# A change to a kernel

A Trainium2 kernel in raw Bass. Each change is traced through the code before it is run; then its result is given, and at the end why.

## The inputs

From the reference program:

~~~python
D_MODEL = 1024
BATCH = 1
SEQ = 256
DEPTH = 2
DEC_BATCH = 8
DEC_SEQ = 4
PAST_LEN = 1024
PAGE_SIZE = 128
N_EVEN = (DEPTH + 1) // 2
N_ODD = DEPTH // 2
EPS = 1e-6
D_A = D_MODEL // 2
CONV_A_WIDTH = 31
GDN_HEADS = 4
GDN_DK = 128
GDN_DV = 128
GDN_CONV = 4
GDN_CHUNK = 64
QKV_W = GDN_HEADS * (2 * GDN_DK + GDN_DV)
IN_AB = 2 * D_A + QKV_W + GDN_HEADS * GDN_DV + 2 * GDN_HEADS
C_PATTERNS = ((128, 1), (512, 4), (2048, 16))
N_GROUPS = len(C_PATTERNS)
C_HEADS = 8
C_HD = D_MODEL // C_HEADS
ROT_DIM = C_HD // 4
ROPE_THETA = 500000.0
ATT_BLOCK = 128
IN_C = 3 * N_GROUPS * C_HEADS * C_HD
PEER_HEADS = 8
N_KEYS = 128
N_EXPERTS = N_KEYS * N_KEYS
PEER_TOPK = 16
PEER_DKEY = 128
PEER_HALF = PEER_DKEY // 2
PEER_BLOCK = 128
PLE_DIM = 256
kernel_name = 'hybrid_conv_delta_dilated_peer_decode_step'
~~~

The reference program's inputs, by name, type and shape:

~~~text
x_prompt: float32 [1, 256, 1024]
x_sample: float32 [8, 4, 1024]
state_conv_a: float32 [1, 8, 30, 512]
state_conv_qkv: float32 [1, 8, 3, 1536]
state_delta: float32 [1, 8, 4, 128, 128]
cache_kv_w128: float32 [1, 8, 128, 2, 8, 128]
cache_kv_w512: float32 [1, 8, 512, 2, 8, 128]
cache_kv_w2048: float32 [1, 8, 1024, 2, 8, 128]
p_prompt: float32 [2, 1, 256, 256]
p_sample: float32 [2, 8, 4, 256]
norm_mix: float32 [2, 1024]
norm_ffn: float32 [2, 1024]
norm_ple: float32 [2, 1024]
norm_final: float32 [1024]
w_in_ab: float32 [1, 1024, 3080]
conv_a_w: float32 [1, 31, 512]
conv_a_b: float32 [1, 512]
ln_a_g: float32 [1, 512]
ln_a_b: float32 [1, 512]
conv_qkv_w: float32 [1, 4, 1536]
a_log: float32 [1, 4]
dt_bias: float32 [1, 4]
gdn_norm_g: float32 [1, 128]
w_out_ab: float32 [1, 1024, 1024]
w_in_c: float32 [1, 1024, 9216]
w_out_c: float32 [1, 1024, 1024]
peer_wq: float32 [2, 1024, 1024]
peer_keys: float32 [2, 8, 2, 128, 64]
peer_u: float32 [2, 16384, 1024]
peer_v: float32 [2, 16384, 1024]
ple_gate: float32 [2, 1024, 1024]
ple_proj: float32 [2, 256, 1024]
~~~

## The kernel

This version passes the check below. Parts that the changes do not touch are left out, as marked.

~~~python
from contextlib import ExitStack
from itertools import chain
import numpy as np
import concourse.bass as bass
from concourse import mybir
F32 = mybir.dt.float32
U32 = mybir.dt.uint32
ALU = mybir.AluOpType
ACT = mybir.ActivationFunctionType
AX_X = mybir.AxisListType.X
D = 1024
KC = D // 128
SEQ, DEC_B, DEC_T = 256, 8, 4
PAST = 1024
NS = DEC_B * DEC_T
NTOK = SEQ + NS
TILES = ((0, 128), (128, 128), (256, NS))
DEPTH = 2
EPS = 1e-6
D_A = 512
CAW = 31
GH, GD = 4, 128
CQW = 4
QKV_W = 1536
IN_AB = 2 * D_A + QKV_W + GH * GD + 2 * GH
CHUNK = 64
PATTERNS = ((128, 1), (512, 4), (2048, 16))
NG, CH, HD = 3, 8, 128
# ... lines 29 to 97 left out
        for gi, (win, dil) in enumerate(PATTERNS):
# ... lines 99 to 112 left out
def first_norm_phase(nc, K, T, hT, ahead):
    x, xs, h, hs, ident = K["x"], K["xs"], K["h"], K["hs"], K["ident"]
    with ExitStack() as ctx:
        P = Phase(nc, ctx, "n0")
        gain, gain_s, four = P.sb("gain", [128, D]), P.sb("gain_s", [128, 256]), P.sb("four", [128, 128])
# ... lines 118 to 125 left out
        with nc.Block() as block:
            @block.sync
            def _(sp):
# ... lines 129 to 134 left out
                sp.dma_start(gain[:], broadcast_rows(T["norm_mix"][0:1, :], D)).then_inc(gain_in, 16)
# ... lines 136 to 139 left out
            def _(pool):
                pool.dma_start(four[:], T["c_four"]).then_inc(four_in, 16)
                pool.dma_start(ident[:], T["c_ident"]).then_inc(ident_in, 16)
            @block.vector
            def _(dve):
# ... lines 145 to 150 left out
                V.tensor_tensor_reduce(out=hs[:], in0=xs[:], in1=xs[:], scale=1.0, scalar=0.0, op0=ALU.mult,
                                       op1=ALU.add, accum_out=st[:, 2, 0:1]).then_inc(part_ready, 1)
# ... lines 153 to 182 left out
            def _(act):
                act.wait_ge(x_in[1], 16)
                nc.scalar.activation(h[:, 1, :], x[:, 1, :], ACT.Square, accum_out=st[:, 1, 0:1]).then_inc(square_done, 1)
                act.wait_ge(mean_ready, 1)
                nc.scalar.activation(st[:, :, 2:3], st[:, :, 1:2], ACT.Sqrt).then_inc(root_ready, 1)
                act.wait_ge(cols_ready, 1)
                nc.scalar.activation(hT[:, :, 0:128], pt[0][:].rearrange("q (k c) -> q k c", k=KC), ACT.Copy)
                act.wait_ge(cols_ready, 3)
                for half in range(2):
                    nc.scalar.activation(hT[:].rearrange("p (j e) n -> p e j n", e=2)[:, half, :, SEQ:],
                                         pt[2][:, half * 128:half * 128 + 128].rearrange("p (j n) -> p j n", j=4),
                                         ACT.Copy)
QC = [4, 5, 6, 7, 0, 1, 2, 3, 8, 9, 10, 11]
AB_COLUMNS = [4, 0, 5, 1, 6, 2, 7, 3] + [8 + n for n in QC] + [20, 21, 22, 23]
def conv_delta_phase(nc, K, T, wring, w_in, w_out_in, mixT, rolls):
    x, h, hT, ident = K["x"], K["h"], K["hT"], K["ident"]
    JOBS_A = [(kind, c) for c in range(4) for kind in ("gate", "value")]
# ... lines 200 to 205 stand in the diff
        def __init__(self, lanes):
            self.heads = [[next(lane), i, lane] for i, lane in enumerate(lanes)]
        def run(self, limit=None):
            while self.heads:
                first = min(self.heads, key=lambda e: e[:2])
                if limit is not None and first[0] >= limit:
                    return
                first[0] = next(first[2], None)
                if first[0] is None:
                    self.heads.remove(first)
    with ExitStack() as ctx:
        P = Phase(nc, ctx, "mix0")
        conv = P.sb("conv", [128, 12, NTOK])
# ... lines 219 to 221 left out
        sqr = early[:, 0:4 * NTOK].rearrange("p (h n) -> p h n", h=4)
        sq, hist = P.sb("sample_q", [128, 12, DEC_B, CQW - 1 + DEC_T]), P.sb("hist_q", [128, 12, DEC_B, CQW - 1])
        last_q, last_a = P.sb("last_q", [128, 12, 3 + DEC_B * 3]), P.sb("last_a", [128, 4, 30 + DEC_B * DEC_T])
        wq, wa = P.sb("taps_q", [128, 12, CQW]), P.sb("taps_a", [128, 4, 34])
# ... lines 226 to 228 left out
        ones, win, scale8, rs = (P.sb("ones", [128, 128]), P.sb("window", [128, 15]), P.sb("head_scale", [8, 1]),
                                 P.sb("roots", [8, NTOK]))
        mean = sig[:, 0, :]
        ca = mixT[:, 0:4, :]
        flat_h = h[:].rearrange("p a b -> p (a b)")
        tail_q, tail_a = flat_h[0:27, 0:1536], flat_h[0:62, 1536:2048]
        vm = flat_h[:, 2048:3072].rearrange("p (b n) -> p b n", b=DEC_B)
        cst, own = P.sb("masks", [128, 1280]), P.sb("owner", [128, DEC_B])
        wab = P.sb("w_ab", [128, KC, 8])
        gate_rows, gn = P.sb("gate_rows", [128, 2, 3, 4]), P.sb("norm_gain", [128, 1])
        S0 = P.sb("S_sample", [128, DEC_B, 4, 128])
        ab, gt = P.sb("ab", [128, 3, 8]), P.sb("g_tmp", [128, 3, 4])
# ... lines 241 to 253 left out
        kd, kd_s = P.sb("k_decay", [128, 2, 4, 128]), P.sb("k_decay_s", [128, 128])
        qe = P.sb("q_exp", [128, 2, 4, 128])
        qz, wz = P.sb("q_wide_s", [128, DEC_B, 4, 32]), P.sb("w_wide_s", [128, DEC_B, 4, 32])
        M = conv[:].rearrange("p c n -> p (c n)")[:, 0:1536].rearrange("p (m h n) -> p m h n", m=3, h=GH)
        S = P.sb("S", [128, 4, 4, 128])
        u_s, vs, os_ = P.sb("u_s", [128, 128]), P.sb("v_new_s", [128, 128]), P.sb("o_s", [128, 128])
        og = conv[:].rearrange("p c n -> p (c n)")[:, 1536:1536 + 4 * NTOK].rearrange("p (h n) -> p h n", h=GH)
        banks = P.ps("banks", [128, 4096])
        bank = [banks[:, i * 512:(i + 1) * 512] for i in range(8)]
        heads = [b.rearrange("q (h c) -> q h c", h=4) for b in bank]
        low = [b[:, 0:256].rearrange("q (h c) -> q h c", h=4) for b in bank]
        high = [b[:, 256:512].rearrange("q (h c) -> q h c", h=4) for b in bank]
# ... lines 266 to 273 left out
        dve_steps, act_steps, pool_steps, stored = (P.sem(n) for n in ("dve_steps", "act_steps", "pool_steps", "stored"))
# ... lines 275 to 278 left out
        padded, last_q_ready, tail_q_ready, tail_q_out, last_a_ready, tail_a_ready, tail_a_out = (
            P.sem(n) for n in ("padded", "last_q_ready", "tail_q_ready", "tail_q_out", "last_a_ready", "tail_a_ready",
                               "tail_a_out"))
        samples_done, moved = P.sem("samples_done"), P.sem("moved")
        sig_done, glu_done, gate_done, ca_ready, mean_ready, centred, spare_ready, var_ready, ln_args, ln_root, ya_ready, ya_done = (
            P.sem(n) for n in ("sig_done", "glu_done", "gate_done", "ca_ready", "mean_ready", "centred", "spare_ready",
# ... lines 285 to 290 left out
        p_ready, p_copied, xx_ready, xx_done, k_rows, rk_done, v_rows, rv_done, solved, uw_done = (
            per_tile(n) for n in ("p_ready", "p_copied", "xx_ready", "xx_done", "k_rows", "rk_done", "v_rows", "rv_done",
                                  "solved", "uw_done"))
        cleared, qz_done, wS_ready, vs_done, os_ready, os_copied, oT_ready, vm_done, s_update, s_added = (
            P.sem(n) for n in ("cleared", "qz_done", "wS_ready", "vs_done", "os_ready", "os_copied", "oT_ready",
                               "vm_done", "s_update", "s_added"))
        state_ready, state_out, m_ready, m_done, q_ready, q_done = (
            P.sem(n) for n in ("state_ready", "state_out", "m_ready", "m_done", "q_ready", "q_done"))
        o_part, o_ready, sqr_done, sqr_s_done, og_done, og_s_done = (
            P.sem(n) for n in ("o_part", "o_ready", "sqr_done", "sqr_s_done", "og_done", "og_s_done"))
        osum_ready, oargs_done, oroot_done, orecip_done, owide_ready = (
            P.sem(n) for n in ("osum_ready", "oargs_done", "oroot_done", "orecip_done", "owide_ready"))
        acc_of = lambda j: bank[6 + j % 2][:, 0:NTOK]
        wpiece = wring[:].rearrange("p c k n -> p (c k n)").rearrange("p (s k n) -> p s k n", s=4, k=KC)
        spare = lambda c: (sig if c < 2 else sqs)[:, c % 2, :]
        half = lambda c: slice(c * CHUNK, (c + 1) * CHUNK)
        chunk_of = lambda n: (n // 2, half(n % 2))
        by_sample = lambda ap: ap.rearrange("p (h b t) -> p h b t", h=GH, b=DEC_B)
        PART = (slice(0, 128), slice(128, NTOK))
# ... lines 310 to 313 left out
        with nc.Block() as block:
            @block.sync
            def _(sp):
# ... lines 317 to 328 left out
                sp.dma_start(win[:], T["c_window"]).then_inc(delta_in, 16)
                sp.dma_start(scale8[:], T["c_head_scale"]).then_inc(delta_in, 16)
                sp.dma_start(gn[:], T["gdn_norm_g"].rearrange("a n -> n a")).then_inc(delta_in, 16)
                sp.dma_start(wa[:], T["taps_a"]).then_inc(a_in, 16)
# ... lines 333 to 335 left out
                for s in range(4, 12):
                    sp.wait_ge(col_ready, 2 * (s - 3))
                    sp.dma_start(wpiece[:, s % 4], T["w_ab"][:, s]).then_inc(w_in[s % 4], 16)
                    if s == 9:
                        sp.dma_start(S0[:].rearrange("p b h n -> p (b h n)"), T["state_rows"]).then_inc(state_in, 16)
                    roll(1)
# ... lines 342 to 348 stand in the diff
                def column(j):
                    s = j // 2
                    if j % 2 == 0:
                        pe.wait_ge(w_in[s % 4], 16 * (s // 4 + 1))
                    if j >= 2:
                        kind, c = JOBS_A[j - 2]
                        pe.wait_ge({"gate": sig_done, "value": glu_done, "qkv": z_ready, "out": gate_done}[kind], c + 1)
# ... lines 356 to 380 left out
                def tile(t):
# ... lines 382 to 400 left out
                    last.then_inc(k_rows[t], 1)
                    for lev in range(6):
                        if lev == 2:
# ... lines 404 to 408 left out
                            last.then_inc(v_rows[t], 1)
# ... lines 410 to 443 left out
                def samples():
# ... lines 445 to 457 left out
                    mm(a[:, 0:128], Lm_s[:, 0, :], ident[:], start=True, stop=True).then_inc(p_ready[2], 1)
# ... lines 459 to 464 left out
                    last.then_inc(k_rows[2], 1)
# ... lines 466 to 479 left out
                    for bb in range(DEC_B):
                        for hd in range(GH):
                            last = mm(b[32 * hd:32 * hd + 32, 128:256], wz[:, bb, hd, :], S0[:, bb, hd, :],
                                      start=(bb == 0), stop=(bb == DEC_B - 1))
                    last.then_inc(wS_ready, 1)
                    yield 22.3
                    pe.wait_ge(vs_done, 1)
                    pe.wait_ge(qz_done, 1)
                    for bb in range(DEC_B):
# ... lines 489 to 512 stand in the diff
                            key += 0.5
# ... lines 514 to 547 stand in the diff
                        last = mm(heads[to][:, hd, :], kd[r, t, hd, :], R[r, t, hd, 0, :], start=(hd == 0),
                                  stop=(n == 0 and hd == GH - 1))
                    return last
                def move(n, to):
                    t, r = chunk_of(n)
                    for hd in range(GH):
                        last = mm(heads[to][:, hd, :], R[r, t, hd, 1, :], kd[r, t, hd, :], start=True, stop=True)
                    last.then_inc(m_ready, 1)
                def carry(n, to):
                    for hd in range(GH):
                        last = mm(heads[to][:, hd, :], M[:, n - 1, hd, :], S[:, n - 1, hd, :], start=False, stop=(hd == GH - 1))
                    last.then_inc(state_ready, 1)
                def query_part(n, dst):
                    t, r = chunk_of(n)
                    for hd in range(GH):
                        last = mm(dst[:, hd, :], R[r, t, hd, 1, :], inT[r, t, hd, :], start=True, stop=True)
                    return last
                def intra(n, dst, first, final):
                    t, r = chunk_of(n)
                    for hd in range(GH):
                        last = mm(dst[:, hd, :], R[r, t, hd, 0, :], inT[r, t, hd, :], start=(first and hd == 0),
                                  stop=(final and hd == GH - 1))
                    return last
                def inter(n, dst):
                    t, r = chunk_of(n)
                    for hd in range(GH):
                        mm(dst[:, hd, :], S[:, n - 1, hd, :], qe[:, t, hd, r], start=False, stop=False)
                def main():
                    yield CHAIN + 1
                    pe.wait_ge(uw_done[0], 2)
                    gain(0, 0).then_inc(state_ready, 1)
                    move(1, 1)
# ... lines 580 to 626 stand in the diff
                    for hd in range(GH):
                        last = mm(heads[1][:, hd, :], over(ident[0:8, hd], 1, 128), rs[:, 0:128], start=True, stop=True)
                    last.then_inc(owide_ready, 1)
                    yield CHAIN + 10
                    pe.wait_ge(orecip_done, 2)
                    pe.wait_ge(og_done, 2)
                    pe.wait_ge(state_out, 4)
                    for hd in range(GH):
                        dst = bank[hd // 2 * 2][:, hd % 2 * 160:hd % 2 * 160 + 160]
                        last = mm(dst, over(ident[0:8, hd], 1, 128), rs[:, 128:NTOK], start=True, stop=True)
# ... lines 637 to 640 left out
                for t, (o, p) in enumerate(TILES[0:2]):
                    for k in range(KC):
                        mm(bank[0][0:p, t * 8:t * 8 + 8], hT[:, k, o:o + p], wab[:, k, :], start=(k == 0), stop=(k == KC - 1))
                for k in range(KC):
                    for hd in range(GH):
# ... lines 646 to 652 stand in the diff
                lanes.run(CROSS)
                for j in range(6, 11):
                    whole(j)
                for j in range(11, 19):
# ... lines 657 to 662 left out
                lanes.run()
            @block.scalar
            def _(act):
# ... lines 666 to 676 left out
                def silu(i):
                    act.wait_ge(conv_done, i + 1)
                    A(conv[:, QC[i], :], conv[:, QC[i], :], ACT.Silu).then_inc(silu_done, 1)
                    if i < 8:
# ... lines 681 to 683 left out
                        A(sqs[:, i % 2, :], conv[:, QC[i], :], ACT.Square).then_inc(square_done, 1)
# ... lines 685 to 699 left out
                def gate_out(c):
                    act.wait_ge(col_ready, FIRST_OUT + c + 1)
                    A(mixT[:, 4 + c, :], acc_of(FIRST_OUT + c), ACT.Silu).then_inc(gate_done, 1)
                def tile(t):
                    for lev in range(1, 6):
                        yield level_key(lev) + 0.5
                        act.wait_ge(p_ready[t], lev + 1)
                        A(P1[:, t], low[2 * t], ACT.Copy).then_inc(p_copied[t], 1)
                    yield CHAIN + 0.5
                    act.wait_ge(solved[t], 1)
                    A(R[:, t, 2:4], bank[2 * t + 1].rearrange("p (h s n) -> p h s n", h=2, s=2), ACT.Copy
                      ).then_inc(uw_done[t], 1)
                def gates():
                    for c, key in enumerate((10.2, 16.2, 20.2, 23.3)):
                        if c == 1:
                            yield 12.9
                            silu(11)
# ... lines 717 to 766 stand in the diff
                sigmoid(1)
                ch.step(A(gate_rows[:, 1], gate_rows[:, 1], ACT.Exp))
                ch(A(gt[:], gt[:], ACT.Exp, scale=-1.0))
                A(gt[:], gt[:], ACT.Ln, bias=1.0).then_inc(soft_ready, 1)
# ... lines 771 to 777 left out
                    take(i)
                    silu(i - 2)
                act.wait_ge(eps_done, 1)
                A(rs[:], rs[:], ACT.Sqrt).then_inc(root_done, 1)
# ... lines 782 to 788 stand in the diff
                ch = Chain(pool, pool_steps)
                G = nc.gpsimd
                G.memset(pq[:, :, 0:3], 0.0).then_inc(padded, 1)
                pool.wait_ge(q_in, 32)
# ... lines 793 to 795 left out
                for c in range(4):
# ... lines 797 to 799 left out
                    taps_of = over(over(wa[:, c, 0:CAW], 1, DEC_T), 1, DEC_B)
                    dst = ca[:, c, SEQ:]
# ... lines 802 to 808 left out
                    G.tensor_scalar(dst, dst, wa[:, c, 31:32], None, ALU.add).then_inc(samples_done, 1)
# ... lines 810 to 822 left out
                G.tensor_copy(last_q[:, :, 0:3], pq[:, :, SEQ:SEQ + 3]).then_inc(last_q_ready, 1)
                G.tensor_copy(last_q[:, :, 3:27].rearrange("p c (b t) -> p c b t", b=DEC_B),
                              sq[:, :, :, DEC_T:]).then_inc(last_q_ready, 1)
                pool.wait_ge(last_q_ready, 2)
# ... lines 827 to 833 left out
                pool.dma_start(wring[:, 1], T["w_out0"][:, 1]).then_inc(w_out_in[1], 16)
                pool.wait_ge(tail_q_out, 3)
                pool.dma_start(T["out_conv_qkv_p"][0, 0], tail_q[0:3, :]).then_inc(stored, 16)
                pool.dma_start(T["out_conv_qkv_s"][0], tail_q[3:27, :]).then_inc(stored, 16)
# ... lines 838 to 846 stand in the diff
            @block.vector
            def _(dve):
                ch = Chain(dve, dve_steps)
                V = nc.vector
                TT, TS, STT = V.tensor_tensor, V.tensor_scalar, V.scalar_tensor_tensor
                begin_at = (0, 19, 31, 36)
                taps = sorted(((c, k) for c in range(4) for k in range(CAW)), key=lambda e: (begin_at[e[0]] + e[1], e[0]))
                tapped = {}
                def tap(n=1):
                    for _ in range(n):
                        if not taps:
                            return
                        c, k = taps.pop(0)
# ... lines 860 to 908 left out
                def normalize(i):
                    dve.wait_ge(wide_ready, i + 1)
                    dve.wait_ge(silu_done, i + 1)
                    TT(conv[:, QC[i], :], conv[:, QC[i], :], bank[1 + i % 5][:, 0:NTOK], ALU.mult).then_inc(norm_done, 1)
                def tile(t):
# ... lines 914 to 925 left out
                    TT(gc[t][:, 3, :], gc[t][:, 1, :], gc[t][:, 0, :], ALU.subtract).then_inc(args_ready[t], 1)
# ... lines 927 to 932 left out
                    TT(inT[:, t], qk, dec[:, t, 0], ALU.mult).then_inc(l_ready[t], 1)
# ... lines 934 to 940 left out
                    TT(XX[:, t, 0], over(id64, 1, GH), low[2 * t], ALU.subtract).then_inc(xx_done[t], 1)
                    yield level_key(0) + 1
                    ch(TT(gc[t][:, 4, :], gc[t][:, 2, :], beta[:, t, :], ALU.mult))
                    dve.wait_ge(k_rows[t], 1)
                    ch.step(TT(R[:, t, :, 1, :], b, over(gc[t][:, 4, :], 2, 128), ALU.mult))
                    TT(kd[:, t], b, over(gc[t][:, 3, :], 2, 128), ALU.mult).then_inc(rk_done[t], 1)
                    for lev in range(1, 6):
# ... lines 948 to 950 left out
                        if lev < 5:
                            d = XX[:, t].rearrange("p s h n -> p (s h n)")
                            TT(d, d, a, ALU.subtract).then_inc(xx_done[t], 1)
                        else:
                            TT(XX[:, t, 0], XX[:, t, 0], low[2 * t], ALU.subtract).then_inc(xx_done[t], 1)
                        if lev == 2:
                            yield level_key(2) + 1.7
                            dve.wait_ge(v_rows[t], 1)
                            TT(R[:, t, :, 0, :], b, over(beta[:, t, :], 2, 128), ALU.mult).then_inc(rv_done[t], 1)
# ... lines 960 to 965 left out
                def samples():
# ... lines 967 to 973 left out
                    TT(gc[2][:, 3, :], gc[2][:, 1, :], gc[2][:, 0, :], ALU.subtract).then_inc(args_ready[2], 1)
# ... lines 975 to 983 left out
                    TT(XX_s[:, 1, :], ident[:], Lm_s[:, 0, :], ALU.subtract).then_inc(l_ready[2], 1)
# ... lines 985 to 987 left out
                    TT(XX_s[:, 0, :], ident[:], a[:, 0:128], ALU.subtract).then_inc(xx_done[2], 1)
                    yield 17.2
                    ch(TT(gc[2][:, 4, :], gc[2][:, 2, :], beta[:, 2, 0:1], ALU.mult))
                    dve.wait_ge(k_rows[2], 1)
                    ch.step(TS(R_s[:, 1, :], b[:, 0:128], gc[2][:, 4, 0:1], None, ALU.mult))
                    ch.step(TS(kd_s[:], b[:, 0:128], gc[2][:, 3, 0:1], None, ALU.mult))
                    TS(R_s[:, 0, :], b[:, 128:256], beta[:, 2, 0:1], None, ALU.mult).then_inc(rk_done[2], 1)
# ... lines 995 to 998 left out
                    TT(diagonal(qz), conv[:, 0:4, SEQ:].rearrange("p h (b t) -> p h b t", b=DEC_B), by_sample(eg_s[:]),
# ... lines 1000 to 1003 left out
                    TT(XX_s[:, 0, :], XX_s[:, 0, :], a[:, 0:128], ALU.subtract).then_inc(xx_done[2], 1)
                    yield 19.8
                    dve.wait_ge(solved[2], 1)
                    ch.step(V.tensor_copy(u_s[:], a[:, 0:128]))
                    V.tensor_copy(diagonal(wz), by_sample(b[:, 0:128])).then_inc(uw_done[2], 1)
                    yield 21.8
# ... lines 1010 to 1058 stand in the diff
                    ch.settle()
                    dve.sem_inc(ya_ready, 1)
                def carry(n, at):
                    t, r = chunk_of(n)
                    dve.wait_ge(m_ready, n)
                    for hd in range(GH):
                        last = STT(out=M[:, n - 1, hd, :], in0=ident[:], scalar=eg[:, t, hd, r.stop - 1:r.stop],
                                   in1=heads[at][:, hd, :], op0=ALU.mult, op1=ALU.subtract)
                    last.then_inc(m_done, 1)
                def main():
                    yield CHAIN + 1
                    dve.wait_ge(k_rows[2], 1)
                    dve.wait_ge(v_rows[0], 1)
                    dve.wait_ge(v_rows[1], 1)
                    ch.settle()
                    dve.wait_ge(qz_done, 1)
# ... lines 1075 to 1092 stand in the diff
                        view = lambda ap: ap[:, :, part * 128:part * 128 + 128].rearrange("p h (c n) -> p h c n", c=2)
                        for c in range(2):
                            cols = slice(part * 128 + c * CHUNK, part * 128 + (c + 1) * CHUNK)
                            last = STT(out=og[:, :, cols], in0=(low, high)[c][at], scalar=gn[:, 0:1],
                                       in1=mixT[:, 4:8, cols], op0=ALU.mult, op1=ALU.mult)
# ... lines 1098 to 1109 stand in the diff
                        yield CHAIN + 10.5 + part
                        dve.wait_ge(owide_ready, part + 1)
                        dve.wait_ge(og_done, part + 1)
                        if part:
                            dve.wait_ge(og_s_done, 1)
# ... lines 1115 to 1117 left out
                            ch.step(TT(pair(mixT[:, 4:8, PART[1]]), pair(og[:, :, PART[1]]), wide, ALU.mult))
                        else:
                            ch.step(TT(mixT[:, 4:8, PART[0]], og[:, :, PART[0]], heads[1], ALU.mult))
                ch.step(V.memset(ab[:], 0.0))
                ch.step(V.memset(ones[:], 1.0))
# ... lines 1123 to 1133 left out
                TT(gt[:], gt[:], ab[:, :, 4:8], ALU.max).then_inc(ab_copied, 1)
# ... lines 1135 to 1139 left out
                STT(out=g[:], in0=gt[:], scalar=-1.0, in1=gate_rows[:, 1], op0=ALU.mult, op1=ALU.mult).then_inc(g_ready, 1)
# ... lines 1141 to 1143 left out
                lanes = Lanes([tile(0), tile(1), samples(), main(), branch()])
# ... lines 1145 to 1150 left out
                TS(rs[:], bank[0][0:8, 0:NTOK], 1.0, EPS, ALU.mult, ALU.add).then_inc(eps_done, 1)
# ... lines 1152 to 1155 left out
                TS(rs[:], rs[:], scale8[:, 0:1], None, ALU.mult).then_inc(rs_ready, 1)
# ... lines 1157 to 1169 left out
NORMS = [("ffn", 0), ("ffn", 2), ("ffn", 1), ("ple", 0), ("next", 0), ("ple", 1), ("next", 1), ("ple", 2), ("next", 2)]
# ... lines 1171 to 1173 left out
def tail_phase(nc, K, T, layer, wring, following, w_out_there=None, copies=()):
    x, xs, h, hs, hT, mixT, ident = (K[n] for n in ("x", "xs", "h", "hs", "hT", "mixT", "ident"))
# ... lines 1176 to 1178 left out
    at = {which: i for i, which in enumerate(NORMS)}
    turned = [which for which in NORMS if which[0] != "next" or not last_layer]
    turn_at = {which: i for i, which in enumerate(turned)}
    with ExitStack() as ctx:
# ... lines 1183 to 1190 left out
        part, partf = P.sb("part", [128, 2, PAIR], U32), P.sb("part_f", [128, 2, PAIR])
# ... lines 1192 to 1213 left out
        gain_in, gain_s_in, four_in, next_in, const_in, ple_in, w_emb_in, hs_in, stored = (
            P.sem(n) for n in ("gain_in", "gain_s_in", "four_in", "next_in", "const_in", "ple_in", "w_emb_in", "hs_in", "stored"))
# ... lines 1216 to 1218 left out
        o_ready, q_ready, q_copied, score_ready, exp_ready, dot_ready, diag_ready, slot_done = (
            P.sem(n) for n in ("o_ready", "q_ready", "q_copied", "score_ready", "exp_ready", "dot_ready",
                               "diag_ready", "slot_done"))
        dve_steps, act_steps, gate_done, tanh_ready, taken = (
            P.sem(n) for n in ("dve_steps", "act_steps", "gate_done", "tanh_ready", "taken"))
# ... lines 1224 to 1232 left out
        with nc.Block() as block:
            @block.vector
            def _(dve):
                ch = Chain(dve, dve_steps)
                V = nc.vector
                def square_sum(kind, g):
# ... lines 1239 to 1244 left out
                    else:
                        V.tensor_tensor_reduce(out=hs[:], in0=xs[:], in1=xs[:], scale=1.0, scalar=0.0, op0=ALU.mult,
                                               op1=ALU.add, accum_out=st[:, q, 0:1]).then_inc(part_ready, 1)
                def mean(kind, g):
# ... lines 1249 to 1255 left out
                    V.tensor_scalar(st[:, q, 1:2], src, 1.0 / D, EPS, ALU.mult, ALU.add).then_inc(mean_ready, 1)
                def scaled(kind, g):
# ... lines 1258 to 1266 left out
                    if g < 2:
                        gain = gain_b if kind == "ple" else gain_a
                        V.scalar_tensor_tensor(out=h[:, g, :], in0=x[:, g, :], scalar=st[:, q, 3:4], in1=gain[:],
                                               op0=ALU.mult, op1=ALU.mult).then_inc(rows_ready, 1)
                    else:
                        gain = gain_s[:, ("ffn", "ple", "next").index(kind), :]
                        V.scalar_tensor_tensor(out=hs[:], in0=xs[:], scalar=st[:, q, 3:4], in1=gain,
                                               op0=ALU.mult, op1=ALU.mult).then_inc(rows_ready, 1)
                def add_out(g, c):
                    if g < 2:
                        cols = slice(c * 512, (c + 1) * 512)
                        dve.wait_ge(o_ready, 1 + 3 * g + c)
                        ch.step(V.tensor_tensor(x[:, g, cols], x[:, g, cols], acc[g][:, cols], ALU.add))
                    else:
                        dve.wait_ge(o_ready, 3)
# ... lines 1282 to 1288 left out
                def add_ple(g, c):
# ... lines 1290 to 1294 left out
                    V.scalar_tensor_tensor(out=to, in0=s, scalar=0.5, in1=to, op0=ALU.mult,
                                           op1=ALU.add).then_inc(taken, 1)
# ... lines 1297 to 1439 left out
                def dot_product(n):
# ... lines 1441 to 1445 left out
                    V.tensor_tensor_reduce(out=u, in0=u, in1=h[:, g, :], scale=1.0, scalar=0.0, op0=ALU.mult,
                                           op1=ALU.add, accum_out=dots[:, n:n + 1]).then_inc(dot_ready, 1)
# ... lines 1448 to 1514 left out
            def _(act):
                ch = Chain(act, act_steps)
                A = nc.scalar.activation
                def root(kind, g):
                    q = at[kind, g]
                    act.wait_ge(mean_ready, q + 1)
                    A(st[:, q, 2:3], st[:, q, 1:2], ACT.Sqrt).then_inc(root_ready, 1)
# ... lines 1522 to 1844 left out
HH = CH // 2
# ... lines 1846 to 1855 left out
def dilated_phase(nc, K, T, wring, w_in, mixT, w_out_in, late_out):
    hT, h, ident = K["hT"], K["h"], K["ident"]
# ... lines 1858 to 1860 left out
        half, kind, g = SECTION(JOBS[n][0])
# ... lines 1862 to 1867 left out
    with ExitStack() as ctx:
# ... lines 1869 to 1882 left out
        v_rows = flat[:, 2560:2944].rearrange("p (g e) -> p g e", g=NG)
# ... lines 1884 to 1916 left out
        with nc.Block() as block:
# ... lines 1918 to 2130 left out
            def _(dve):
# ... lines 2132 to 2134 left out
                def rotate(n):
# ... lines 2136 to 2138 left out
                    heads = HH if t < 2 else 1
# ... lines 2140 to 2373 left out
            def _(sp):
                def store(n):
# ... lines 2376 to 2378 left out
                    heads = slice(half * HH, half * HH + HH)
# ... lines 2380 to 2449 left out
def build(nc, T):
    with ExitStack() as ctx:
        P = Phase(nc, ctx, "all", clears=False)
        K = {"x": P.sb("x", [128, 2, D]), "xs": P.sb("xs", [128, 256]), "ident": P.sb("ident", [128, 128]),
# ... lines 2454 to 2487 left out
def roll_cache(eng, T, gi, cache_out, samples=range(DEC_B)):
# ... lines 2489 to 2497 left out
def kernel(**inputs):
# ... lines 2499 to 2506 left out
    heads = lambda p: np.asarray(inputs[p][0]).reshape(1, GH)
# ... lines 2508 to 2512 left out
    cols = lambda a: np.ascontiguousarray(np.moveaxis(np.asarray(a).reshape(*np.shape(a)[:-1], -1, 128), (-1, -2), (0, 1)))
# ... lines 2514 to 2544 left out
    T = {k: nc.dram_tensor(f"in_{k}", a.shape, mybir.dt.from_np(a.dtype), kind="ExternalInput").ap()
         for k, a in arrays.items()}
# ... lines 2547 to 2551 left out
~~~

## The check

Each version is built for the chip and then run in the instruction-level simulator with its race detector on. The run must end, and the outputs must be finite and agree with the reference within bounds. A version can fail by a data race, a semaphore race, a deadlock, NaN or inf, wrong values, a read of memory that it has not written, or a refusal by the build. The simulator fills memory that was never written with NaN and refuses most reads of bytes that still belong to an earlier tile.

## Change 1, to the kernel above

~~~diff
--- before.py
+++ after.py
@@ -200,6 +200,7 @@
     JOBS_A += [("qkv", i) for i in range(12)] + [("out", c) for c in range(4)]
     FIRST_QKV, FIRST_OUT = 8, 20
     LEVELS = (6, 6, 2)
+    UPDATE_AT = (4, 6, 6, 4)
     GATES, CROSS, CHAIN = 0, 10, 24
     level_key = lambda lev: 12 + 2 * lev
     class Lanes:
@@ -342,7 +343,7 @@
                 sp.dma_start(T["out_conv_a_s"][0, :, 0:26, :], T["state_conv_a"][0, :, 4:30, :]).then_inc(moved, 16)
                 roll(len(late))
                 sp.wait_ge(moved, 16)
-                sp.wait_ge(stored, 16 * (5 + DEC_B))
+                sp.wait_ge(stored, 16 * (5 + GH))
             @block.tensor
             def _(pe):
                 mm = nc.tensor.matmul
@@ -489,24 +490,38 @@
                         for hd in range(GH):
                             mm(a[32 * hd:32 * hd + 32, 0:128], qz[:, bb, hd, :], S0[:, bb, hd, :], start=(bb == 0), stop=False)
                     mm(a[:, 0:128], inT_s[:], vs[:], start=False, stop=True).then_inc(os_ready, 1)
-                    yield CHAIN + 0.4
+                    yield 22.9
                     pe.wait_ge(os_copied, 1)
-                    nc.tensor.transpose(b[:, 0:128], os_[:], ident[:]).then_inc(oT_ready, 1)
+                    pe.wait_ge(ln_args, 1)
+                    nc.tensor.transpose(bank[6][:, 0:128], os_[:], ident[:]).then_inc(oT_ready, 1)
                     for hd in range(GH):
                         r = slice(32 * hd, 32 * hd + 32)
-                        yield CHAIN + (1.7, 2.7, 3.7, 5.7)[hd]
+                        yield (23.2, CHAIN + 1.7, CHAIN + 5.5, CHAIN + 8.5)[hd]
                         if hd == 0:
                             pe.wait_ge(vm_done, 1)
+                        elif hd == 1:
                             pe.wait_ge(og_s_done, 1)
+                            pe.wait_ge(gate_done, 4)
+                        elif hd == 2:
+                            pe.wait_ge(s_added, 2)
                         else:
-                            pe.wait_ge(s_added, hd)
+                            pe.wait_ge(s_added, 3)
+                            pe.wait_ge(m_done, 3)
+                            pe.wait_ge(q_done, 2)
                         for hf in range(2):
-                            last = mm(bank[4 + hf], kd_s[r, :], vm[r, hf * 4:hf * 4 + 4, :], start=True, stop=True)
+                            last = mm(bank[UPDATE_AT[hd] + hf], kd_s[r, :], vm[r, hf * 4:hf * 4 + 4, :],
+                                      start=True, stop=True)
                         last.then_inc(s_update, 1)
                 def columns():
                     key = CROSS + 1.5
                     for j in (21, 22, 23):
                         steps = column(j)
+                        yield key
+                        if j == 22:
+                            pe.wait_ge(tail_q_out, 1)
+                        if j == 23:
+                            pe.wait_ge(tail_q_out, 3)
+                            pe.wait_ge(tail_a_out, 1)
                         for _ in range(KC):
                             yield key
                             next(steps)
@@ -514,34 +529,38 @@
                         for _ in steps:
                             pass
                 def branch():
-                    yield CHAIN + 0.6
+                    yield 20.6
                     pe.wait_ge(gate_done, 3)
                     pe.wait_ge(ca_ready, 1)
                     for c in range(4):
                         last = mm(bank[6][:, 0:NTOK], ones[:], ca[:, c, :], start=(c == 0), stop=(c == 3))
                     last.then_inc(mean_ready, 1)
-                    yield CHAIN + 1.4
-                    pe.wait_ge(gate_done, 4)
+                    yield 21.6
                     for c in range(4):
                         pe.wait_ge(spare_ready, c + 1)
-                        last = mm(bank[7][:, 0:NTOK], ones[:], spare(c), start=(c == 0), stop=(c == 3))
+                        last = mm(bank[6][:, 0:NTOK], ones[:], spare(c), start=(c == 0), stop=(c == 3))
                     last.then_inc(var_ready, 1)
-                    for part in range(3):
-                        yield CHAIN + 2.6 + part
-                        pe.wait_ge(last_q_ready, 2)
-                        pe.wait_ge(ln_args, 1)
-                        if part:
-                            pe.wait_ge(tail_q_out, part)
+                def tails():
+                    for part, key, at in ((0, 13.2, 6), (1, 16.4, 7), (2, 18.6, 7)):
+                        yield key
+                        if part == 0:
+                            pe.wait_ge(last_q_ready, 2)
+                            pe.wait_ge(gate_done, 1)
+                        elif part == 1:
+                            pe.wait_ge(gate_done, 2)
+                        else:
+                            pe.wait_ge(tail_a_out, 1)
                         for c in range(4):
-                            last = nc.tensor.transpose(bank[6 + part % 2][0:27, c * 128:c * 128 + 128],
+                            last = nc.tensor.transpose(bank[at][0:27, c * 128:c * 128 + 128],
                                                        last_q[:, 4 * part + c, :], ident[:])
                         last.then_inc(tail_q_ready, 1)
-                    yield CHAIN + 5.6
-                    pe.wait_ge(last_a_ready, 2)
-                    pe.wait_ge(tail_q_out, 3)
-                    for c in range(4):
-                        last = nc.tensor.transpose(bank[7][0:62, c * 128:c * 128 + 128], last_a[:, c, :], ident[:])
-                    last.then_inc(tail_a_ready, 1)
+                        if part == 1:
+                            yield 17.6
+                            pe.wait_ge(last_a_ready, 2)
+                            pe.wait_ge(tail_q_out, 2)
+                            for c in range(4):
+                                last = nc.tensor.transpose(bank[7][0:62, c * 128:c * 128 + 128], last_a[:, c, :], ident[:])
+                            last.then_inc(tail_a_ready, 1)
                 def gain(n, to):
                     t, r = chunk_of(n)
                     for hd in range(GH):
@@ -580,47 +599,49 @@
                     pe.wait_ge(uw_done[1], 2)
                     gain(1, 2)
                     move(2, 3)
+                    pe.wait_ge(s_added, 1)
+                    query_part(1, low[5])
+                    query_part(3, high[5]).then_inc(q_ready, 1)
+                    query_part(2, low[4]).then_inc(q_ready, 1)
                     yield CHAIN + 2
                     pe.wait_ge(state_out, 1)
                     pe.wait_ge(m_done, 1)
                     carry(1, 2)
-                    move(3, 0)
-                    query_part(1, low[1])
-                    query_part(3, high[1]).then_inc(q_ready, 1)
+                    gain(2, 0)
+                    intra(0, low[1], True, False).then_inc(o_part, 1)
                     yield CHAIN + 3
                     pe.wait_ge(m_done, 2)
-                    gain(2, 3)
+                    intra(2, low[3], True, False).then_inc(o_part, 1)
                     pe.wait_ge(state_out, 2)
-                    carry(2, 3)
-                    pe.wait_ge(m_done, 3)
-                    query_part(2, low[0]).then_inc(q_ready, 1)
+                    carry(2, 0)
                     yield CHAIN + 4
                     pe.wait_ge(q_done, 1)
-                    intra(0, low[1], True, False).then_inc(o_part, 1)
                     inter(1, high[1])
                     pe.wait_ge(o_part, 1)
                     intra(1, high[1], False, True).then_inc(o_ready, 1)
+                    move(3, 5)
+                    gain(3, 2)
+                    pe.wait_ge(q_done, 2)
+                    inter(2, low[3])
                     yield CHAIN + 5
-                    pe.wait_ge(q_done, 2)
-                    intra(2, low[0], True, False).then_inc(o_part, 1)
-                    inter(2, low[0])
                     pe.wait_ge(state_out, 3)
-                    inter(3, high[0])
+                    inter(3, high[3])
                     pe.wait_ge(o_part, 2)
-                    intra(3, high[0], False, True).then_inc(o_ready, 1)
-                    gain(3, 2)
-                    carry(3, 2)
+                    intra(3, high[3], False, True).then_inc(o_ready, 1)
                     for part in range(2):
-                        yield CHAIN + 6 + 2 * part
+                        yield CHAIN + 6 + part
                         pe.wait_ge(sqr_done, part + 1)
                         if part:
                             pe.wait_ge(sqr_s_done, 1)
                             pe.wait_ge(oargs_done, 1)
                         cols = PART[part]
                         for hd in range(GH):
-                            last = mm(bank[3][0:8, cols], win[:, 7 - hd:15 - hd], sqr[:, hd, cols], start=(hd == 0),
+                            last = mm(bank[0][0:8, cols], win[:, 7 - hd:15 - hd], sqr[:, hd, cols], start=(hd == 0),
                                       stop=(hd == GH - 1))
                         last.then_inc(osum_ready, 1)
+                    yield CHAIN + 8
+                    pe.wait_ge(m_done, 3)
+                    carry(3, 2)
                     yield CHAIN + 9
                     pe.wait_ge(orecip_done, 1)
                     pe.wait_ge(og_done, 1)
@@ -646,7 +667,7 @@
                         last = mm(bank[0][32 * hd:32 * hd + 32, 16:18], hT[:, k, SEQ:],
                                   wab[:, k, :].rearrange("p (a h) -> p h a", h=GH)[:, hd, :], start=(k == 0), stop=(k == KC - 1))
                 last.then_inc(ab_ready, 1)
-                lanes = Lanes([tile(0), tile(1), samples(), main(), branch(), columns()])
+                lanes = Lanes([tile(0), tile(1), samples(), main(), branch(), tails(), columns()])
                 for j in range(2, 6):
                     whole(j)
                 pe.wait_ge(delta_in, 16 * 5)
@@ -717,50 +738,54 @@
                         yield key
                         gate_out(c)
                 def samples():
-                    yield CHAIN + 0.7
+                    yield 23.35
                     act.wait_ge(oT_ready, 1)
-                    A(sqr[:, :, SEQ:], bank[5][:, 0:128].rearrange("p (h n) -> p h n", h=GH), ACT.Square
+                    A(sqr[:, :, SEQ:], bank[6][:, 0:128].rearrange("p (h n) -> p h n", h=GH), ACT.Square
                       ).then_inc(sqr_s_done, 1)
                 def branch():
-                    yield CHAIN + 1.2
+                    yield 21.2
                     for c in range(4):
                         act.wait_ge(centred, c + 1)
                         A(spare(c), ca[:, c, :], ACT.Square).then_inc(spare_ready, 1)
-                    yield CHAIN + 2.2
+                    yield 22.2
+                    act.wait_ge(ln_args, 1)
+                    A(mean, mean, ACT.Sqrt).then_inc(ln_root, 1)
+                    yield 23.6
+                    act.wait_ge(ya_ready, 1)
+                    for c in range(4):
+                        A(ca[:, c, :], ca[:, c, :], ACT.Silu, scale=wa[:, c, 32:33], bias=wa[:, c, 33:34]).then_inc(ya_done, 1)
+                    yield 23.9
+                    A(gt[0:8, 0, 0:1], scale8[:], ACT.Sqrt)
+                def tails():
+                    yield 12.95
                     A(last_a[:, :, 0:30], pa[:, :, SEQ:SEQ + 30], ACT.Copy).then_inc(last_a_ready, 1)
                     A(last_a[:, :, 30:62].rearrange("p c (b t) -> p c b t", b=DEC_B),
                       sa[:, :, :, 30:34], ACT.Copy).then_inc(last_a_ready, 1)
-                    act.wait_ge(ln_args, 1)
-                    A(mean, mean, ACT.Sqrt).then_inc(ln_root, 1)
-                    for part in range(3):
-                        yield CHAIN + 2.8 + part
+                    for part, key, at in ((0, 13.7, 6), (1, 16.7, 7), (2, 19.1, 7)):
+                        yield key
                         act.wait_ge(tail_q_ready, part + 1)
-                        A(tail_q[:, part * 512:part * 512 + 512], bank[6 + part % 2][0:27, :], ACT.Copy
-                          ).then_inc(tail_q_out, 1)
-                    yield CHAIN + 5.8
-                    act.wait_ge(tail_a_ready, 1)
-                    A(tail_a, bank[7][0:62, :], ACT.Copy).then_inc(tail_a_out, 1)
+                        A(tail_q[:, part * 512:part * 512 + 512], bank[at][0:27, :], ACT.Copy).then_inc(tail_q_out, 1)
+                        if part == 1:
+                            yield 18.1
+                            act.wait_ge(tail_a_ready, 1)
+                            A(tail_a, bank[7][0:62, :], ACT.Copy).then_inc(tail_a_out, 1)
                 def main():
-                    for n, at in ((0, 0), (1, 2), (2, 3)):
+                    for n, at in ((0, 0), (1, 2), (2, 0)):
                         yield CHAIN + 1.5 + n
                         act.wait_ge(state_ready, n + 1)
                         A(S[:, n], heads[at], ACT.Copy).then_inc(state_out, 1)
-                    for part, at in ((0, 1), (1, 0)):
+                    for part, at in ((0, 1), (1, 3)):
                         yield CHAIN + 4.5 + part
                         act.wait_ge(o_ready, part + 1)
                         A(sqr[:, :, part * 128:part * 128 + 128].rearrange("p h (c n) -> p c h n", c=2),
                           bank[at].rearrange("p (c h n) -> p c h n", c=2, h=GH), ACT.Square).then_inc(sqr_done, 1)
-                    yield CHAIN + 6
-                    act.wait_ge(state_ready, 4)
-                    A(S[:, 3], heads[2], ACT.Copy).then_inc(state_out, 1)
                     for part in range(2):
                         yield CHAIN + 7 + part
                         act.wait_ge(oargs_done, part + 1)
                         A(rs[:, PART[part]], rs[:, PART[part]], ACT.Sqrt).then_inc(oroot_done, 1)
-                    yield CHAIN + 20
-                    act.wait_ge(ya_ready, 1)
-                    for c in range(4):
-                        A(ca[:, c, :], ca[:, c, :], ACT.Silu, scale=wa[:, c, 32:33], bias=wa[:, c, 33:34]).then_inc(ya_done, 1)
+                    yield CHAIN + 9
+                    act.wait_ge(state_ready, 4)
+                    A(S[:, 3], heads[2], ACT.Copy).then_inc(state_out, 1)
                 sigmoid(0)
                 act.wait_ge(ab_copied, 1)
                 ch.step(A(beta[:], ab[:, :, 0:4], ACT.Sigmoid))
@@ -782,7 +807,7 @@
                 take(11)
                 silu(9)
                 silu(10)
-                Lanes([tile(0), tile(1), main(), gates(), samples(), branch()]).run()
+                Lanes([tile(0), tile(1), main(), gates(), samples(), branch(), tails()]).run()
                 act.wait_ge(ya_done, 4)
             @block.gpsimd
             def _(pool):
@@ -838,9 +863,9 @@
                 pool.wait_ge(tail_a_out, 1)
                 pool.dma_start(T["out_conv_a_p"][0, 0], tail_a[0:30, :]).then_inc(stored, 16)
                 pool.dma_start(T["out_conv_a_s"][0, :, 26:30, :], tail_a[30:62, :]).then_inc(stored, 16)
-                pool.wait_ge(s_added, GH)
-                for b in range(DEC_B):
-                    pool.dma_start(T["out_delta_s"][0, b].rearrange("h k v -> k h v"), S0[:, b, :, :]
+                for h in range(GH):
+                    pool.wait_ge(s_added, h + 1)
+                    pool.dma_start(T["out_delta_s"][0][:, h].rearrange("b k v -> k b v"), S0[:, :, h, :]
                                    ).then_inc(stored, 16)
                 pool.wait_ge(state_out, 4)
                 pool.dma_start(T["out_delta_p"][0, 0].rearrange("h k v -> k h v"), S[:, 3]).then_inc(stored, 16)
@@ -1010,49 +1035,54 @@
                     dve.wait_ge(wS_ready, 1)
                     ch.settle()
                     TT(vs[:], u_s[:], b[:, 128:256], ALU.subtract).then_inc(vs_done, 1)
-                    yield CHAIN + 0.1
+                    yield 22.5
                     dve.wait_ge(os_ready, 1)
                     V.tensor_copy(os_[:], a[:, 0:128]).then_inc(os_copied, 1)
+                    yield 22.6
                     dve.wait_ge(vs_done, 1)
                     TT(vm, over(vs[:], 1, DEC_B), over(own[:], 2, 128), ALU.mult).then_inc(vm_done, 1)
-                    yield CHAIN + 1.65
+                    yield 23.45
                     dve.wait_ge(sqr_s_done, 1)
                     dve.wait_ge(gate_done, 4)
-                    STT(out=og[:, :, SEQ:], in0=b[:, 0:128].rearrange("p (h n) -> p h n", h=GH), scalar=gn[:, 0:1],
+                    dve.wait_ge(k_rows[2], 1)
+                    dve.wait_ge(v_rows[0], 1)
+                    dve.wait_ge(v_rows[1], 1)
+                    STT(out=og[:, :, SEQ:], in0=bank[6][:, 0:128].rearrange("p (h n) -> p h n", h=GH), scalar=gn[:, 0:1],
                         in1=mixT[:, 4:8, SEQ:], op0=ALU.mult, op1=ALU.mult).then_inc(og_s_done, 1)
                     for h in range(GH):
-                        yield CHAIN + (2.55, 3.6, 4.3, 6.2)[h]
+                        yield (23.7, CHAIN + 4, CHAIN + 6.7, CHAIN + 8.7)[h]
                         dve.wait_ge(s_update, h + 1)
                         for b8 in range(DEC_B):
                             col = 32 * h + DEC_T * b8 + DEC_T - 1
                             last = STT(out=S0[:, b8, h, :], in0=S0[:, b8, h, :], scalar=eg_s[:, col:col + 1],
-                                       in1=heads[4 + b8 // 4][:, b8 % 4, :], op0=ALU.mult, op1=ALU.add)
+                                       in1=heads[UPDATE_AT[h] + b8 // 4][:, b8 % 4, :], op0=ALU.mult, op1=ALU.add)
                         last.then_inc(s_added, 1)
                 def branch():
                     key = level_key(0) + 0.6
                     yield key
                     for _ in convolve(11):
                         yield key
-                    step = (CHAIN - 0.5 - key) / len(taps)
+                    step = (20.3 - key) / len(taps)
                     while taps:
                         key += step
                         yield key
                         tap()
-                    yield CHAIN - 0.3
+                    yield 20.4
                     ch.settle()
                     dve.wait_ge(samples_done, 4)
                     dve.sem_inc(ca_ready, 1)
-                    yield CHAIN + 0.9
+                    yield 20.9
                     dve.wait_ge(mean_ready, 1)
                     for c in range(4):
                         STT(out=ca[:, c, :], in0=bank[6][:, 0:NTOK], scalar=-1.0 / D_A, in1=ca[:, c, :],
                             op0=ALU.mult, op1=ALU.add).then_inc(centred, 1)
-                    yield CHAIN + 1.9
+                    yield 21.9
                     dve.wait_ge(var_ready, 1)
-                    TS(mean, bank[7][:, 0:NTOK], 1.0 / D_A, EPS, ALU.mult, ALU.add).then_inc(ln_args, 1)
-                    yield CHAIN + 3.7
+                    TS(mean, bank[6][:, 0:NTOK], 1.0 / D_A, EPS, ALU.mult, ALU.add).then_inc(ln_args, 1)
+                    yield 22.55
                     dve.wait_ge(ln_root, 1)
                     ch(V.reciprocal(mean, mean))
+                    yield 22.7
                     dve.wait_ge(centred, 4)
                     for c in range(4):
                         ch.step(TT(ca[:, c, :], ca[:, c, :], mean, ALU.mult))
@@ -1075,18 +1105,17 @@
                     carry(1, 1)
                     carry(2, 3)
                     yield CHAIN + 2.5
-                    carry(3, 0)
                     dve.wait_ge(q_ready, 1)
                     for i, n in enumerate((1, 3)):
                         t, r = chunk_of(n)
-                        last = TT(qe[:, t, :, r], qe[:, t, :, r], (low, high)[i][1], ALU.subtract)
+                        last = TT(qe[:, t, :, r], qe[:, t, :, r], (low, high)[i][5], ALU.subtract)
                         if i == 0:
                             ch.step(last)
                     last.then_inc(q_done, 1)
                     yield CHAIN + 3.5
                     dve.wait_ge(q_ready, 2)
-                    TT(qe[:, 1, :, half(0)], qe[:, 1, :, half(0)], low[0], ALU.subtract).then_inc(q_done, 1)
-                    for part, at in ((0, 1), (1, 0)):
+                    TT(qe[:, 1, :, half(0)], qe[:, 1, :, half(0)], low[4], ALU.subtract).then_inc(q_done, 1)
+                    for part, at in ((0, 1), (1, 3)):
                         yield CHAIN + 4.6 + part
                         dve.wait_ge(sqr_done, part + 1)
                         dve.wait_ge(gate_done, 4)
@@ -1098,12 +1127,13 @@
                             if c == 0:
                                 ch.step(last)
                         last.then_inc(og_done, 1)
+                    carry(3, 5)
                     for part in range(2):
                         yield CHAIN + 6.5 + part
                         dve.wait_ge(osum_ready, part + 1)
-                        TS(rs[:, PART[part]], bank[3][0:8, PART[part]], 1.0 / GD, EPS, ALU.mult, ALU.add).then_inc(oargs_done, 1)
+                        TS(rs[:, PART[part]], bank[0][0:8, PART[part]], 1.0 / GD, EPS, ALU.mult, ALU.add).then_inc(oargs_done, 1)
                     for part in range(2):
-                        yield CHAIN + 8.5 + part
+                        yield CHAIN + (7.4, 8.9)[part]
                         dve.wait_ge(oroot_done, part + 1)
                         V.reciprocal(rs[:, PART[part]], rs[:, PART[part]]).then_inc(orecip_done, 1)
                     for part in range(2):
~~~

### Trace

1. The hunks in diff order.
- `UPDATE_AT = (4, 6, 6, 4)` is a new constant of PSUM bank bases.
- The final `stored` wait becomes `16 * (5 + GH)`.
- PE `samples`: the transpose goes to bank 6, state updates use banks 4/5 or 6/7, and the waits change.
- PE `columns`: added waits on `tail_q_out` and `tail_a_out`.
- PE `branch`: earlier keys, and the variance sum moves from bank 7 to bank 6. A new lane `tails` uses banks 6, 7, 7, 7.
- PE `main`: queries in banks 5 and 4, `gain(2, 0)`, `move(3, 5)`, outputs in banks 1 and 3, head sums in bank 0.
- ACT: `samples`, `branch`, `tails` and `main` follow, with a dummy Sqrt into `gt`.
- Pool: four per-head stores replace eight per-sample ones.
- DVE: matching keys and banks, `carry(3, 5)` later.

2. `stored` count. The printed Pool stores are qkv_p, qkv_s, a_p, a_s and delta_p, which is 5, and the loop over `h in range(GH)` adds 4. That gives 9 * 16 = 144, and the wait is 16 * (5 + 4) = 144. Head h is stored after `s_added` reaches h + 1, and `S0[:, :, h, :]` is exactly what the h-th DVE loop writes. The count agrees.

3. Tail banks. `acc_of(j)` is `bank[6 + j % 2]`, so j = 20 and 22 use bank 6, and 21 and 23 use bank 7. Tail 0 (bank 6) waits for `gate_done` 1, the reader of column 20, and column 22 waits for `tail_q_out` 1. Tail 1 (bank 7) waits for `gate_done` 2, the reader of column 21. `tail_a` waits for `tail_q_out` 2, tail 2 waits for `tail_a_out` 1, and column 23 waits for `tail_q_out` 3 and `tail_a_out` 1. Every change of owner of bank 7 has a wait. Keys: tail 2 is issued at 18.6, its copy at 19.1, and column 23 starts near 19.5, so no cycle arises there.

4. The mean in bank 6. PE at 20.6 waits for `gate_done` 3, the ACT read of column 22, and then writes `bank[6][:, 0:NTOK]`. DVE at 20.9 waits for `mean_ready` 1 and issues four instructions, each with `in0=bank[6][:, 0:NTOK]` and each ending `.then_inc(centred, 1)`. So bank 6 is read four times, and only `centred` = 4 says that the reads are over.

5. The variance, now in the same bank. Does anything hold its first matmul until the fourth read? The lines are `pe.wait_ge(spare_ready, c + 1)` and `last = mm(bank[6][:, 0:NTOK], ones[:], spare(c), start=(c == 0), ...)`. ACT does `act.wait_ge(centred, c + 1)` and then `A(spare(c), ca[:, c, :], ACT.Square).then_inc(spare_ready, 1)`.
- c = 0: the matmul needs `spare_ready` 1, which needs `centred` 1. DVE reads c = 1, 2, 3 may still be outstanding.
- c = 1: `spare_ready` 2 needs `centred` 2. Reads 2 and 3 may be outstanding.
- c = 3: only here are all four reads implied.
The c = 0 matmul has `start=True` and overwrites columns 0 to 287, the very ones the later STT instructions read as the mean. With the old bank 7 the gradual wait was harmless; here it is not.

6. Could another wait issued on PE between 20.6 and 21.6 supply the order? The printed waits nearby are `vs_done` and `qz_done` after key 22.3, and `os_copied` and `ln_args` at 22.9, all later. `ln_args` orders the sample transpose after the variance read, which is another pair. Some tile and sample lines near those keys are left out; for the printed ones, level 5 has key 22. A hidden wait would have to cover the last read of the 20.9 group, and no printed line there shows one. Nor does timing separate them: the three remaining DVE reads are 288 fp32 elements each from PSUM, against one ACT Square and a matmul. The Trainium skill's PSUM page says that the hardware does not arbitrate a TensorE write against a VectorE read of one bank and quadrant; it raises a collision error, and readers mostly get wrong data. The suspicion stands as a fault.

7. Bank 6 afterwards. `ln_args` follows DVE's read of the variance, PE waits for it before transposing `os_`, and DVE's `og` read waits for `sqr_s_done`, so the two readers are ordered. Head 1 waits for `og_s_done` and `gate_done` 4 before taking banks 6 and 7; head 2 waits for `s_added` 2. These close.

8. Banks 4 and 5. Head 0's update is read before `s_added` 1, for which `main` waits before `query_part(1, low[5])`. `move(3, 5)` follows `q_done` 1; the second of the two DVE reads, issued after the first, carries the increment. Head 3 waits for `m_done` 3 (the bank 5 read by `carry(3, 5)`) and `q_done` 2 (the bank 4 read). No gap.

9. Banks 0 to 3. `gain(2, 0)` follows `state_out` 1. `intra(2, low[3])` follows `m_done` 2. `gain(3, 2)` follows `state_out` 2. The head sums in bank 0 follow the `state_out` 3 wait at `CHAIN + 5`. `intra(0, low[1], True, False)` opens bank 1 after `m_done` 1, and the high half accumulates with no second start. These close as well.

10. Deadlock. `move(3, 5)` is at PE +4 and `carry(3, 5)` follows DVE's part 1 `og`, which needs `o_ready` 2 from PE +5; PE waits for `m_done` 3 only at +8. Head 2 at PE +5.5 needs DVE +4. ACT's `gate_out(3)` at 23.3 needs column 23, whose waits are met at 19.1. No cycle appears. The dummy Sqrt rewrites one column of `gt`, last read for `g` much earlier, before the DVE instructions whose `centred` counts ACT waits for; some lines ordering it after the earlier writes are left out.

11. Weighing. The one firm finding is the variance matmul writing bank 6 while up to three DVE reads of the mean remain. No printed semaphore orders them, so the race detector is expected to report it before any value comparison, although corrupted means would also be possible. The forecast is a data race on PSUM bank 6.

Verdict before the run: it fails with a data race (chance of passing: 5 in 100).

### Result

The version failed with a data race.

~~~text
PsumBankConflict: PSUM bank conflict (core 0): PE WRITE(mix0_banks) and the earlier DVE READ(mix0_banks) both use PSUM bank 6, partitions 0-31, and nothing orders them: the earlier instruction is DVE instruction #326 and engine PE is only synchronized with DVE instructions through #323.
Prior Instruction I-2126 : DVE TensorScalarPtr out=[dt.float32@all_mixT_set+864:[[2304, 128], [1, 288]]] in=[dt.float32@mix0_banks_set+3072:[[4096, 128], [1, 288]], -0.001953125, dt.float32@all_mixT_set+864:[[2304, 128], [1, 288]]] op0=AluOpType.mult reverse0=False op1=AluOpType.add reverse1=False apply_transpose=False is_tensor_scalar_addr=False is_scalar_tensor_tensor=True is_tensor_tensor_scan=False negate_second_output=False  update:S[mix0_centred]++1
Current Instruction I-914 :  PE Matmult wait:S[mix0_spare_ready]>=1 out=[dt.float32@mix0_banks_set+3072:[[4096, 128], [1, 288]]] in=[dt.float32@mix0_sig_set:[[576, 128], [1, 288]], dt.float32@mix0_ones_set:[[128, 128], [1, 128]]] start_tensor_calc=True stop_tensor_calc=False tile_size=(128, 128) tile_position=(0, 0) 
~~~

## Trying a fix

Step 5 found this fault. The message's I-914 is its c = 0 matmul, held only by `spare_ready` >= 1; I-2126, DVE #326, is the last of its four mean reads of bank 6, with PE synchronized through #323. A repair that keeps bank 6 can require `centred` 4 before the first matmul.

~~~diff
--- before.py
+++ after.py
@@ -537,4 +537,5 @@
                     last.then_inc(mean_ready, 1)
                     yield 21.6
+                    pe.wait_ge(centred, 4)
                     for c in range(4):
                         pe.wait_ge(spare_ready, c + 1)
~~~

The fourth `centred` increment follows all four DVE reads, so no variance matmul can overwrite the mean early, and the bank stays as the change chose it. DVE reaches that count after `mean_ready`, which PE has already issued, so no cycle arises; the count of 4 is final. The remaining risk is a second fault behind this one, in left-out lines or the earlier writes of `og`, `sqr` and `gt`. Chance of passing: 84 in 100.

The patched version passed the check.

The run confirms that with `pe.wait_ge(centred, 4)` the patched version ends without a race and with correct outputs in the simulator; it was not run on a chip. The patch cures the fault. It gives up only the overlap of the early variance matmuls with the remaining mean reads, which was the fault, and keeps bank 6. A single wait for `spare_ready` 4 before the loop would also do, but would hold PE for ACT's squares too.

## Why change 1 failed

The rule, from the Trainium skill's PSUM page, is to guard PSUM by bank and quadrant: an overlapping TensorE write and VectorE read raise a collision error, and the read mostly returns wrong data. Before the change the variance sum went to bank 7 behind `pe.wait_ge(gate_done, 4)`, so the gradual waits had to order only its operands. On hardware a late read would also find the mean overwritten.

The trace in hindsight. Step 5 decided it, by counting that `spare_ready` 1 implies only `centred` 1 while four reads are due; step 4 had set up that count. Both hold.

Step 6 rested partly on left-out PE lines, where a hidden wait might have supplied the order; the message settles that doubt. Step 10 left part of the order of the dummy Sqrt on `gt` to left-out lines. The patched version differs from the failing one only by the added wait and passes, so that doubt is settled in the simulator, and the closings in steps 2, 3 and 7 to 9 stand there.

To carry over. When a change moves a matmul sum into a PSUM bank that another engine reads in the same quadrants in several instructions, check that the wait before the first writing matmul implies the last of those reads, since a per-piece wait that was enough for a separate bank proves only the first.
